# Carrying FFN1 up-projection partial sums between contraction groups by preloading the PSUM banks

A Trainium2 kernel in Tile, reviewed for correctness before it was run.

## The reference

~~~python
import jax, jax.numpy as jnp
from jax import lax
import numpy as np
D_MODEL = 2048
BATCH = 1
SEQ = 256
DEPTH = 1
RET_HEADS = 8
RET_QK_DIM = 128
RET_V_DIM = 256
RET_CHUNK = 128
RET_ROPE_BASE = 10000.0
SWA_Q_HEADS = 32
SWA_KV_HEADS = 8
SWA_HEAD_DIM = 64
SWA_WINDOW = 128
SWA_BLOCK = 128
D_FF = 5632
NORM_EPS = 1e-6
NEG_INF = -1e30
RET_QK_W = RET_HEADS * RET_QK_DIM
RET_V_W = RET_HEADS * RET_V_DIM
SWA_Q_W = SWA_Q_HEADS * SWA_HEAD_DIM
SWA_KV_W = SWA_KV_HEADS * SWA_HEAD_DIM
IN_SIZES = [RET_QK_W, RET_QK_W, RET_V_W, RET_V_W, SWA_Q_W, SWA_KV_W, SWA_KV_W, D_MODEL, D_MODEL]
IN_WIDTH = sum(IN_SIZES)
IN_SPLITS = [int(v) for v in np.cumsum(IN_SIZES)[:-1]]
N_MOD = 9
kernel_name = 'hybrid_retention_swa_macaron_adaln'
def rms_norm(x, gain):
    xf = x.astype(jnp.float32)
    y = xf * lax.rsqrt(jnp.mean(xf * xf, axis=-1, keepdims=True) + NORM_EPS)
    return (y * gain.astype(jnp.float32)).astype(x.dtype)
def modulate(h, shift, scale):
    return h * (1.0 + scale[:, None, :]) + shift[:, None, :]
def swiglu(h, w_gu, w_down):
    gate, up = jnp.split(h @ w_gu, 2, axis=-1)
    return (jax.nn.silu(gate) * up) @ w_down
def rotary(t, pos):
    half = t.shape[-1] // 2
    inv_freq = 1.0 / (RET_ROPE_BASE ** (jnp.arange(half, dtype=jnp.float32) / half))
    ang = pos[:, None] * inv_freq[None, :]
    cos = jnp.cos(ang)[None, :, None, :]
    sin = jnp.sin(ang)[None, :, None, :]
    t1, t2 = t[..., :half], t[..., half:]
    return jnp.concatenate([t1 * cos - t2 * sin, t2 * cos + t1 * sin], axis=-1)
def retention_chunkwise(q, k, v):
    b, s, h, dk = q.shape
    dv = v.shape[-1]
    C = RET_CHUNK
    n = s // C
    log_gamma = jnp.log(1.0 - 2.0 ** (-5.0 - jnp.arange(h, dtype=jnp.float32)))
    idx = jnp.arange(C, dtype=jnp.float32)
    diff = idx[:, None] - idx[None, :]
    intra_decay = jnp.where(diff[None] >= 0,
                            jnp.exp(log_gamma[:, None, None] * jnp.maximum(diff, 0.0)[None]), 0.0)
    k = k * (dk ** -0.5)
    qc = q.reshape(b, n, C, h, dk)
    kc = k.reshape(b, n, C, h, dk)
    vc = v.reshape(b, n, C, h, dv)
    scores = jnp.einsum('bnqhd,bnkhd->bnhqk', qc, kc) * intra_decay[None, None]
    intra = jnp.einsum('bnhqk,bnkhe->bnqhe', scores, vc)
    k_decay = jnp.exp(log_gamma[None, :] * (C - 1.0 - idx[:, None]))
    chunk_kv = jnp.einsum('bnkhd,kh,bnkhe->nbhde', kc, k_decay, vc)
    chunk_decay = jnp.exp(log_gamma * C)[None, :, None, None]
    def step(state, kv):
        return chunk_decay * state + kv, state
    _, prev = lax.scan(step, jnp.zeros((b, h, dk, dv), jnp.float32), chunk_kv)
    q_decay = jnp.exp(log_gamma[None, :] * (idx[:, None] + 1.0))
    cross = jnp.einsum('bnqhd,nbhde->bnqhe', qc, prev) * q_decay[None, None, :, :, None]
    return (intra + cross).reshape(b, s, h, dv)
def swa_with_sinks(q, k, v, sinks):
    b, s, hq, d = q.shape
    hkv = k.shape[2]
    g = hq // hkv
    L = SWA_BLOCK
    n = s // L
    qb = q.reshape(b, n, L, hkv, g, d)
    def band(t):
        tp = jnp.pad(t, ((0, 0), (L, 0), (0, 0), (0, 0)))
        prev = tp[:, :s].reshape(b, n, L, hkv, d)
        cur = t.reshape(b, n, L, hkv, d)
        return jnp.concatenate([prev, cur], axis=2)
    kb, vb = band(k), band(v)
    logits = jnp.einsum('bnqhgd,bnkhd->bnhgqk', qb, kb).astype(jnp.float32) * (d ** -0.5)
    iq = jnp.arange(L)[:, None]
    ik = jnp.arange(2 * L)[None, :]
    rel = iq + L - ik
    blk = jnp.arange(n)[:, None, None]
    valid = (rel >= 0)[None] & (rel < SWA_WINDOW)[None] & (blk * L - L + ik[None] >= 0)
    logits = jnp.where(valid[None, :, None, None], logits, NEG_INF)
    sink = jnp.broadcast_to(sinks.reshape(hkv, g).astype(jnp.float32)[None, None, :, :, None, None],
                            logits.shape[:-1] + (1,))
    probs = jax.nn.softmax(jnp.concatenate([logits, sink], axis=-1), axis=-1)[..., :-1]
    out = jnp.einsum('bnhgqk,bnkhd->bnqhgd', probs.astype(v.dtype), vb)
    return out.reshape(b, s, hq * d)
def token_mixing(h, w_in, w_ret_branch, w_swa_branch, w_out, sinks):
    b, s, _ = h.shape
    rq, rk, rv, rg, sq, sk, sv, gl_ret, gl_swa = jnp.split(h @ w_in, IN_SPLITS, axis=-1)
    pos = jnp.arange(s, dtype=jnp.float32)
    rq = rotary(rq.reshape(b, s, RET_HEADS, RET_QK_DIM).astype(jnp.float32), pos)
    rk = rotary(rk.reshape(b, s, RET_HEADS, RET_QK_DIM).astype(jnp.float32), pos)
    rv = rv.reshape(b, s, RET_HEADS, RET_V_DIM).astype(jnp.float32)
    ro = retention_chunkwise(rq, rk, rv)
    ro = ro * lax.rsqrt(jnp.mean(ro * ro, axis=-1, keepdims=True) + NORM_EPS)
    ro = (jax.nn.silu(rg.astype(jnp.float32)) * ro.reshape(b, s, RET_V_W)).astype(h.dtype)
    y_ret = ro @ w_ret_branch
    so = swa_with_sinks(sq.reshape(b, s, SWA_Q_HEADS, SWA_HEAD_DIM),
                        sk.reshape(b, s, SWA_KV_HEADS, SWA_HEAD_DIM),
                        sv.reshape(b, s, SWA_KV_HEADS, SWA_HEAD_DIM), sinks)
    y_swa = so @ w_swa_branch
    merged = jax.nn.sigmoid(gl_ret) * y_ret + jax.nn.sigmoid(gl_swa) * y_swa
    return merged @ w_out
def setup_inputs(seed: int = 0) -> dict:
    key = jax.random.key(seed)
    ks = jax.random.split(key, 18)
    f32 = jnp.float32
    D = D_MODEL
    def nrm(k, shape, scale):
        return jax.random.normal(k, shape, f32) * scale
    return {
        'x': nrm(ks[0], (BATCH, SEQ, D), 1.0),
        'c': nrm(ks[1], (BATCH, D), 1.0),
        'w_ada': nrm(ks[2], (DEPTH, D, N_MOD * D), 0.5 * D ** -0.5),
        'b_ada': nrm(ks[3], (DEPTH, N_MOD * D), 0.01),
        'norm_ffn1': 1.0 + nrm(ks[4], (DEPTH, D), 0.02),
        'w_ffn1_gu': nrm(ks[5], (DEPTH, D, 2 * D_FF), D ** -0.5),
        'w_ffn1_down': nrm(ks[6], (DEPTH, D_FF, D), D_FF ** -0.5),
        'norm_mix': 1.0 + nrm(ks[7], (DEPTH, D), 0.02),
        'w_in': nrm(ks[8], (DEPTH, D, IN_WIDTH), D ** -0.5),
        'w_ret_branch': nrm(ks[9], (DEPTH, RET_V_W, D), RET_V_W ** -0.5),
        'w_swa_branch': nrm(ks[10], (DEPTH, SWA_Q_W, D), SWA_Q_W ** -0.5),
        'w_out': nrm(ks[11], (DEPTH, D, D), D ** -0.5),
        'sinks': nrm(ks[12], (DEPTH, SWA_Q_HEADS), 1.0),
        'norm_ffn2': 1.0 + nrm(ks[13], (DEPTH, D), 0.02),
        'w_ffn2_gu': nrm(ks[14], (DEPTH, D, 2 * D_FF), D ** -0.5),
        'w_ffn2_down': nrm(ks[15], (DEPTH, D_FF, D), D_FF ** -0.5),
        'norm_final': 1.0 + nrm(ks[16], (D,), 0.02),
    }
def reference(x, c, w_ada, b_ada, norm_ffn1, w_ffn1_gu, w_ffn1_down, norm_mix, w_in,
              w_ret_branch, w_swa_branch, w_out, sinks, norm_ffn2, w_ffn2_gu, w_ffn2_down,
              norm_final):
    b = x.shape[0]
    c_act = jax.nn.silu(c)
    for l in range(DEPTH):
        mod = (c_act @ w_ada[l] + b_ada[l]).reshape(b, N_MOD, D_MODEL)
        h = modulate(rms_norm(x, norm_ffn1[l]), mod[:, 0], mod[:, 1])
        x = x + 0.5 * mod[:, 2][:, None, :] * swiglu(h, w_ffn1_gu[l], w_ffn1_down[l])
        h = modulate(rms_norm(x, norm_mix[l]), mod[:, 3], mod[:, 4])
        x = x + mod[:, 5][:, None, :] * token_mixing(h, w_in[l], w_ret_branch[l], w_swa_branch[l],
                                                      w_out[l], sinks[l])
        h = modulate(rms_norm(x, norm_ffn2[l]), mod[:, 6], mod[:, 7])
        x = x + 0.5 * mod[:, 8][:, None, :] * swiglu(h, w_ffn2_gu[l], w_ffn2_down[l])
    return rms_norm(x, norm_final)
_drawn_inputs = setup_inputs
def setup_inputs(seed=0):
    import zlib
    import numpy as np
    out = dict(_drawn_inputs(seed))
    spreads = {}
    factors = {'b_ada': 6.85,
     'norm_ffn1': 8.0,
     'norm_mix': 8.0,
     'sinks': 64.0,
     'norm_ffn2': 21.86,
     'norm_final': 8.57}
    for name, (base, spread) in spreads.items():
        noise = np.random.default_rng([zlib.crc32(name.encode()), seed]).standard_normal(out[name].shape)
        drawn = base * np.exp(spread * noise) if base else spread * noise
        out[name] = __import__('jax').numpy.asarray(drawn.astype(out[name].dtype))
    for name, factor in factors.items():
        out[name] = (out[name] * factor).astype(out[name].dtype)
    return out
~~~

## The kernel before

This version passed the check below.

Parts that the change does not touch are left out, as marked.

~~~python
from contextlib import ExitStack
import numpy as np
import concourse.bass as bass
import concourse.tile as tile
from concourse import mybir
from concourse._compat import with_exitstack
F32 = mybir.dt.float32
F32R = mybir.dt.float32r
U16 = mybir.dt.uint16
AF = mybir.ActivationFunctionType
ALU = mybir.AluOpType
AX = mybir.AxisListType
PSUM = bass.MemoryType.PSUM
P = 128
S = 256
D = 2048
DFF = 5632
NT = S // P
KD = D // P
KF = DFF // P
CH = 512
KB = 4
EPS = 1e-6
RAWS = 4
EARLY = 8
RH, RDK, RDV = 8, 128, 256
QH, KVH, HD = 32, 8, 64
O_RQ, O_RK, O_RV, O_RG = 0, 1024, 2048, 4096
O_SQ, O_SK, O_SV, O_GR, O_GS = 6144, 8192, 8704, 9216, 11264
C_ID = 0
C_COS = C_ID + P
C_SIN = C_COS + NT * 64
C_MASK = C_SIN + NT * 64
C_DEC = C_MASK + 3 * P
C_END = C_DEC + RH * 2 * P
# ... lines 36 to 89 left out
):
# ... lines 91 to 93 left out
    one = ctx.enter_context(tc.tile_pool(name="one", bufs=1))
    raws = ctx.enter_context(tc.tile_pool(name="raws", bufs=RAWS))
    wsp = ctx.enter_context(tc.tile_pool(name="wsp", bufs=3))
    asp = ctx.enter_context(tc.tile_pool(name="asp", bufs=2))
    slots = ctx.enter_context(tc.tile_pool(name="slots", bufs=4))
    tmp = ctx.enter_context(tc.tile_pool(name="tmp", bufs=5))
    flat = ctx.enter_context(tc.tile_pool(name="flat", bufs=3))
    back = ctx.enter_context(tc.tile_pool(name="back", bufs=4))
    two = ctx.enter_context(tc.tile_pool(name="two", bufs=2))
    psa = ctx.enter_context(tc.tile_pool(name="psa", bufs=4, space=PSUM))
    psm = ctx.enter_context(tc.tile_pool(name="psm", bufs=2, space=PSUM))
    psd = ctx.enter_context(tc.tile_pool(name="psd", bufs=2, space=PSUM))
    HALF = -0.5
# ... lines 107 to 110 left out
    def acc_bank():
        return psa.tile([P, CH], F32, tag="acc", name=nm("pa"))
    def bank():
        return psm.tile([P, CH], F32, tag="ps", name=nm("ps"))
    def side_bank():
        return psd.tile([P, CH], F32, tag="pd", name=nm("pd"))
    def t512():
        return tmp.tile([P, CH], F32, tag="t512", name=nm("t"))
    def a512():
        return t512()
    def slot():
        return slots.tile([P, KD * S], F32, tag="slot", name=nm("slot"))
    def small(n, tag):
        return two.tile([P, n], F32, tag=tag, name=nm(tag))
    small_c = one.tile([P, C_DEC], F32, tag="small_c", name="small_c")
    ident = small_c[:, C_ID : C_ID + P]
    c_row = one.tile([P, D], F32, tag="row", name="c_row")[0:1, :]
# ... lines 128 to 139 left out
    x_sb = one.tile([P, NT, D], F32, tag="x", name="x_sb")
    eps = one.tile([P, 1], F32, tag="eps", name="eps")
# ... lines 142 to 144 left out
    sink_b = one.tile([P, QH], F32, tag="sink", name="sink_b")
    cact = one.tile([P, D], F32, tag="cact", name="cact")
# ... lines 147 to 150 left out
    gains = one.tile([P, 3, KD], F32, tag="gains", name="gains")
    bcols = one.tile([P, 9, KD], F32, tag="bcols", name="bcols")
    all_b = bcols.rearrange("p m k -> p (m k)")
    def columns_first():
# ... lines 155 to 157 left out
        nc.scalar.mul(gains[:, 0, :], pt[:, :KD], HALF)
        nc.scalar.copy(all_b[:, :P], pt[:, P : 2 * P])
    def columns_rest():
        pt = bank()
        n, at = 2 * KD, 9 * KD - P
        with tc.issue_after(newest[-1]):
            nc.tensor.transpose(pt[:, :n], rows[:n, 3 * P :], ident[:n, :n])
            nc.tensor.transpose(
# ... lines 166 to 171 left out
    modc = one.tile([P, 9, KD], F32, tag="modc", name="modc")
    AQ = 4
# ... lines 174 to 178 left out
    def ada_pass(k, w, sums, q, passes=AQ):
        at = slice(q * D // passes, (q + 1) * D // passes)
        nc.vector.tensor_tensor_reduce(
# ... lines 182 to 186 left out
            op0=ALU.mult,
            op1=ALU.add,
            accum_out=sums[:, k, q : q + 1],
        )
    def ada_sums():
        return two.tile([P, KD, AQ], F32, tag="sums", name=nm("sums"))
    def ada_end(m, ks, sums, i=None, passes=AQ):
        dest = modc[:, m, ks]
        if passes > 1:
            nc.vector.tensor_reduce(
                out=dest, in_=sums[:, ks, :passes], axis=AX.X, op=ALU.add
            )
            nc.vector.tensor_add(dest, dest, bcols[:, m, ks])
        else:
            nc.vector.tensor_add(dest, sums[:, ks, 0], bcols[:, m, ks])
        if i is not None:
            nc.vector.tensor_mul(dest, dest, gains[:, i, ks])
    def raw_row():
        raw = raws.tile([P, KB, CH], F32, tag="raw", name=nm("raw"))
# ... lines 206 to 213 left out
    def conditioning(outputs, place, behind):
# ... lines 215 to 217 left out
        for m, gain, row in outputs:
            sums = ada_sums()
            for k in range(KD):
                for q in range(AQ):
                    for i in range(step // AQ, min((step + pace["ahead"]) // AQ + 1, len(tiles))):
                        if i not in held:
                            held[i] = place()
                            ada_load(*tiles[i], held[i])
                    if behind is not None and step < 2 * AQ:
                        with tc.issue_after(behind.ins):
                            ada_pass(k, held[step // AQ], sums, q)
                    else:
                        ada_pass(k, held[step // AQ], sums, q)
                    step += 1
                    if k == KD - 1 and q == AQ - 1:
                        ada_end(m, slice(0, KD), sums, gain)
                        if row is not None:
                            gate_out(m, row)
                    yield
# ... lines 237 to 242 left out
    def gate_row():
        return one.tile([P, D], F32, tag="row", name=nm("row"))
    gate_d = [tc.dram_tile([D], F32, name=f"gate_d{i}") for i in range(3)]
    def gate_load(row, m):
        return nc.gpsimd.dma_start(row, gate_d[m // 3][None, :].broadcast_to([P, D]))
    pace = {"steps": iter(()), "rate": 0.0, "due": 0.0, "behind": None}
    def set_pace(outputs, halves, place, ahead):
        assert next(pace["steps"], None) is None
        pace["steps"] = conditioning(outputs, place, pace["behind"])
        pace["rate"] = len(outputs) * KD * AQ / halves
        pace["due"] = 0.0
        pace["ahead"] = ahead
    def tick():
        pace["due"] += pace["rate"]
        while pace["due"] >= 1.0:
            pace["due"] -= 1.0
            next(pace["steps"], None)
    turns = []
    def turn_step():
        for one_turn in list(turns):
            if next(one_turn, turns) is turns:
                turns.remove(one_turn)
    def soon(one_turn):
        next(one_turn)
        turns.append(one_turn)
    side = []
    def step():
        while side:
            try:
                next(side[0])
                break
            except StopIteration:
                side.pop(0)
    def load(w, kb, c0):
        raw = raws.tile([P, KB, CH], F32, tag="raw", name=nm("raw"))
        nc.sync.dma_start(raw, w[c0 // CH, :, kb * KB : (kb + 1) * KB, :])
        return raw
    def products(banks, ah, al, wh, wl, starts, ends, halves=range(NT)):
        n = ah.shape[1]
        parts = ((ah, wh), (al, wh), (ah, wl))
        for i, (act, weights) in enumerate(parts):
            for j in range(n):
                for t in halves:
                    product = nc.tensor.matmul(
                        banks[t],
                        act[:, j, t * P : (t + 1) * P],
                        weights[:, j, :],
                        start=starts and i == 0 and j == 0,
                        stop=ends and i == 2 and j == n - 1,
                    )
        newest.append(product.ins)
        del newest[:-1]
    def split(pool, tag, src, n, hi_engine="act"):
        k = src.shape[1]
        hi = pool.tile([P, 2, n], F32R, tag=tag + "h", name=nm(tag + "h"))[:, :k, :]
        lo = pool.tile([P, 2, n], F32R, tag=tag + "l", name=nm(tag + "l"))[:, :k, :]
        cast.append(nc.scalar.copy(hi, src).ins)
        del cast[:-1]
        low.append(nc.vector.tensor_sub(lo, src, hi.bitcast(F32)).ins)
        del low[:-1]
        return hi, lo
    cast, low, newest = [], [], []
    def pair_tile():
        return asp.tile([P, 2, CH], F32, tag="a", name=nm("a"))
    class Held:
        def __init__(self):
            self.hi = one.tile([P, KD, S], F32R, tag="hh", name=nm("hh"))
            self.lo = one.tile([P, KD, S], F32R, tag="hl", name=nm("hl"))
        def pair(self, k2):
            return self.hi[:, 2 * k2 : 2 * k2 + 2, :], self.lo[:, 2 * k2 : 2 * k2 + 2, :]
    class Whole:
        def __init__(self, tiles):
            self.tiles = tiles
        def pair(self, k2, home=None):
            t = self.tiles[k2 * 2 // KD]
            j = (2 * k2) % KD
            v = t.rearrange("p (k s) -> p k s", s=S)[:, j : j + 2, :]
            if home is None:
                both = pair_tile()
                home = [both[:, i].bitcast(F32R) for i in range(2)]
            hi, lo = (one_half.rearrange("p (k s) -> p k s", k=2) for one_half in home)
            nc.scalar.copy(hi, v)
            nc.vector.tensor_sub(lo, v, hi.bitcast(F32))
            return hi, lo
    class Kept(Whole):
        def __init__(self, tiles, home):
# ... lines 329 to 331 left out
        def pair(self, k2, home=None):
            if k2 < 4:
                return super().pair(k2, home)
            if k2 not in self.made:
                both = self.home[:, k2 - 4, :].rearrange("p (i n) -> p i n", i=2)
                self.made[k2] = super().pair(k2, [both[:, i] for i in range(2)])
            return self.made[k2]
    def gemm_part(act, w, col0s, banks, kb, KT, ahead=None, close=None):
        pairs = [act.pair(kb * 2 + h) for h in range(2)]
        for i, c0 in enumerate(col0s):
            raw = None if ahead else load(w, kb, c0)
            for h in range(2):
                if ahead:
                    wh, wl = ahead[h]
                else:
                    wh, wl = split(wsp, "w", raw[:, 2 * h : 2 * h + 2, :], CH)
                ah, al = pairs[h]
                ends = kb * KB + 2 * h + 2 == KT or (i == close and h == 1)
                products(banks[i], ah, al, wh, wl, kb + h == 0, ends)
                tick()
            turn_step()
# ... lines 353 to 358 left out
    def home_tile():
        return slots.tile([P, 2, KD * P], F32R, tag="slot", name=nm("home"))
# ... lines 361 to 364 left out
    def at_first_use(make):
        made = []
        def get():
            if not made:
                made.append(make())
            return made[0]
        return get
    def weight(w, kb, c0, home=None):
        raw = load(w, kb, c0)
        def part(h):
# ... lines 375 to 377 left out
            hi, lo = (home[i][:, 2 * h : 2 * h + 2, :] for i in range(2))
            nc.scalar.copy(hi, src)
            nc.vector.tensor_sub(lo, src, hi.bitcast(F32))
            return hi, lo
        return part
    def weight_by_parts(w, kb, c0, home=None):
        raw = load(w, kb, c0)
        made = {}
        def high(h):
            if home is None:
                made[h] = [
                    wsp.tile([P, 2, CH], F32R, tag=tag, name=nm(tag)) for tag in ("wh", "wl")
                ]
            else:
                views = home()
                made[h] = [view[:, 2 * h : 2 * h + 2, :] for view in views]
            nc.scalar.copy(made[h][0], raw[:, 2 * h : 2 * h + 2, :])
        def low(h):
            hi, lo = made[h]
# ... lines 397 to 407 left out
    def turn_by_dma(dest, src, pool=flat, tag="flat"):
        held = {}
        def apart():
            planes = pool.tile([P, CH], F32, tag=tag, name=nm("flat"))
            planes = planes.bitcast(U16).rearrange("p (i n) -> p i n", i=2)
            with tc.issue_after(cast[-1]):
                for i in range(2):
                    nc.scalar.copy(planes[:, i, :], words(src)[:, :, i])
            held["planes"] = planes
        def turn():
            turned = back.tile([P, 2, KB, P], U16, tag="back", name=nm("back"))
# ... lines 419 to 424 left out
        def together():
            with tc.issue_after(cast[-1]):
                for i in range(2):
                    nc.scalar.copy(into[:, :, :, i], held["turned"][:, i])
        return apart, turn, together
    def rsqrt(v, n):
# ... lines 431 to 436 left out
        nc.vector.tensor_scalar(
            out=q, in0=q, scalar1=-0.5, scalar2=1.5, op0=ALU.mult, op1=ALU.add
        )
        nc.vector.tensor_mul(r, r, q)
        return r
    def flat_tile():
        return flat.tile([P, CH], F32, tag="flat", name=nm("flat"))
# ... lines 444 to 447 left out
    def mean_of_three(ssq, t):
        b = small(1, "base")
        nc.vector.tensor_reduce(
            out=b, in_=ssq[:, t * 4 : t * 4 + 3], axis=AX.X, op=ALU.add
        )
        nc.vector.tensor_scalar(
            out=b, in0=b, scalar1=1.0 / D, scalar2=EPS, op0=ALU.mult, op1=ALU.add
        )
        return b
    class Root:
# ... lines 458 to 465 left out
        def mean(self):
            nc.vector.tensor_scalar(
                out=self.v, in0=self.last, scalar1=1.0 / D, scalar2=self.base,
                op0=ALU.mult, op1=ALU.add,
            )
        def near(self):
# ... lines 472 to 474 left out
        def nearer(self):
            nc.vector.scalar_tensor_tensor(
                out=self.r, in0=self.q, scalar=-3.0, in1=self.r, op0=ALU.add, op1=ALU.mult
            )
        def all(self):
# ... lines 480 to 487 left out
    def parts_of_h(held, k, h):
        h = h.rearrange("p (k s) -> p k s", s=S)
        nc.scalar.copy(held.hi[:, k : k + 2, :], h)
        nc.vector.tensor_sub(held.lo[:, k : k + 2, :], h, held.hi[:, k : k + 2, :].bitcast(F32))
    def add_gated(bank, t, c0, gate, ssq):
# ... lines 493 to 499 left out
        square_sum(ssq[:, t * 4 + ci : t * 4 + ci + 1], xs)
    def later(work, then=None, quick=False):
        (a0, t0, m0), (a1, t1, m1) = work
        order = [a0, a1, None, None, None, t0, t1, None, m0]
        for f in order[:7] + order[7 + quick :]:
            yield
            if f is not None:
                f()
        m1()
        if then is not None:
            then()
    def later_by_pairs(work):
# ... lines 512 to 530 left out
    def later_at_once(work):
        for which, steps in enumerate((4, 1, 0)):
            for parts in work:
                parts[which]()
            for _ in range(steps):
                yield
    def swiglu_up(banks_g, banks_u, tiles, ci, parts=None, by_dma=False):
        k0 = ci * KB
        dest = tiles[k0 // KD].rearrange("p (k s) -> p k s", s=S)
        kk = k0 % KD
        work = []
        for t in range(NT):
            s = t512()
            g, u = banks_g[t], banks_u[t]
            if parts is not None:
                nc.vector.tensor_add(s, g, parts[0][t])
                nc.vector.tensor_add(parts[1][t], u, parts[1][t])
# ... lines 548 to 566 left out
    ORDERED = {mybir.EngineType.PE, mybir.EngineType.DVE, mybir.EngineType.Activation}
# ... lines 568 to 572 left out
    def down_product(act, w, gate, KT, spare, before, after, parted=False):
# ... lines 574 to 587 left out
        with tc.manual_schedule(engines=ORDERED):
# ... lines 589 to 593 left out
            def place(kb, h):
                if kept and kb >= a:
                    return None
                if kb >= a:
                    halves = home[:, (kb - a) * 2 + h].rearrange("p (i n) -> p i n", i=2)
                    return [halves[:, i] for i in range(2)]
                if kb == a - 1:
                    return None
                return [back.tile([P, CH], F32R, tag="back", name=nm("back")) for _ in range(2)]
            for kb in (a - 2, a - 1, a, b):
                wt = weight(w, kb, c0s[0])
                pairs[kb] = []
                for h in range(2):
                    pairs[kb].append(act.pair(kb * 2 + h, place(kb, h)))
                    products(
                        banks[0], *pairs[kb][h], *wt(h), kb + h == 0, kb == b and h == 1
                    )
                n = {a - 2: a - 2, a - 1: a, a: b, b: a - 1}[kb]
# ... lines 612 to 616 left out
            def last(t, which, to=None, cs=slice(0, CH)):
                to = banks[1] if to is None else to
                for kb, h, (wh, wl) in which:
                    starts = kb == a - 2 and h == 0 if parted else kb + h == 0
                    products(
                        to, *pairs[kb][h], wh[:, :, cs], wl[:, :, cs],
                        starts, kb == b and h == 1, [t],
                    )
            last(0, steps)
# ... lines 626 to 630 left out
            if parted:
                cols = [slice(i * CH // 2, (i + 1) * CH // 2) for i in range(2)]
                ends = [banks[1][1], bank()]
                def half_done(i):
                    cs = cols[i]
                    yh = t512()[:, cs]
                    xs = x_sb[:, 1, c0 + cs.start : c0 + cs.stop]
                    nc.vector.tensor_mul(
                        yh, ends[i][:, cs], gate[:, c0 + cs.start : c0 + cs.stop]
                    )
                    nc.vector.tensor_add(xs, xs, yh)
# ... lines 642 to 646 left out
                after(
                    [Root(ssq, t) for t in range(NT)],
                    (lambda t: add_gated(banks[1][t], t, c0, gate, ssq), half_done),
                    [
                        lambda i=i: last(1, steps, [None, ends[i][:, cols[i]]], cols[i])
                        for i in range(2)
                    ],
# ... lines 654 to 670 left out
    ORDER = """
# ... lines 672 to 679 left out
    ON_ACT = (2, 3, 3, 3, 2, 3, 3, 3)
    def into_norm(m_shift, w, c0, c1):
# ... lines 682 to 689 left out
        def after(roots, adding, tail):
# ... lines 691 to 709 left out
            def mods(t, kb, on_act):
                if (t, kb) not in hs:
                    hs[t, kb] = t512()
                for j in range(KB):
# ... lines 714 to 718 left out
                    shift = modc[:, m_shift, k : k + 1]
                    src = ps[t, kb][not on_act][:, js]
                    if on_act:
                        nc.scalar.activation(
                            hs[t, kb][:, js], src, AF.Identity, bias=shift, scale=scale
                        )
                    else:
                        nc.vector.tensor_scalar(
                            out=hs[t, kb][:, js], in0=src, scalar1=scale, scalar2=shift,
                            op0=ALU.mult, op1=ALU.add,
                        )
            def of_held(t, kb):
                ks, ts = slice(kb * KB, (kb + 1) * KB), slice(t * P, (t + 1) * P)
                h4 = hs[t, kb].rearrange("p (k s) -> p k s", s=P)
                return h4, held.hi[:, ks, ts], held.lo[:, ks, ts]
            def high(t, kb):
                h4, hi, _ = of_held(t, kb)
                nc.scalar.copy(hi, h4)
            def low(t, kb):
                h4, hi, lo = of_held(t, kb)
                nc.vector.tensor_sub(lo, h4, hi.bitcast(F32))
            def head(t, kb, h):
                if not banks:
                    banks.extend(acc_bank() for _ in range(NT))
                k2 = kb * 2 + h
                products(
                    banks, *held.pair(k2), *parts[kb, h], k2 == 0, 2 * k2 + 2 == KD, [t]
                )
            whole = {"mul": gated, "add": added, "sq": squared, "tail": lambda i: tail[i]()}
            whole.update({"rs": lambda t: roots[t].root(), "v": lambda t: roots[t].mean()})
            whole.update({"q": lambda t: roots[t].near(), "r": lambda t: roots[t].nearer()})
            block = {"n": norm, "t": turn, "h": high, "l": low, "p": head}
            block["ma"] = lambda t, kb: mods(t, kb, True)
            block["md"] = lambda t, kb: mods(t, kb, False)
            for word in ORDER:
                name = word.rstrip("0123456789")
                if word[0] in "wx":
                    of, h, low_part = word[:-2], int(word[-2]), word[-1] == "d"
                    wide[of][low_part](h)
                    if low_part and of != "x":
                        parts[int(of[1]), h] = wide[of][2][h]
                elif name in whole:
# ... lines 761 to 771 left out
    behind = [[back.tile([P, CH], F32, tag="back", name=nm("back")) for _ in range(NT)] for _ in range(2)]
    def part_of(n):
        if n < 2:
            return behind[n]
# ... lines 776 to 799 left out
    first_raw = raws.tile([P, KB, CH], F32, tag="raw", name=nm("raw"))
# ... lines 801 to 808 left out
    def square(t, ci, on_act):
        dest = ssq[:, t * 4 + ci : t * 4 + ci + 1]
        xs = x_sb[:, t, ci * CH : (ci + 1) * CH]
        if on_act:
            square_sum(dest, xs, flat_tile)
            return
        nc.vector.tensor_tensor_reduce(
            out=flat_tile(), in0=xs, in1=xs, scale=1.0, scalar=0.0,
            op0=ALU.mult, op1=ALU.add, accum_out=dest,
        )
    def turned_x(k0):
        xn = [t512()[:, : 2 * P] for _ in range(NT)]
        for t in range(NT):
            nc.scalar.mul(xn[t], x_sb[:, t, k0 * P : (k0 + 2) * P], r[:, t : t + 1])
        turned = [bank()[:, :S] for _ in range(2)]
        for i in range(2):
            for t in range(NT):
                nc.tensor.transpose(
                    turned[i][:, t * P : (t + 1) * P], xn[t][:, i * P : (i + 1) * P], ident
                )
        return turned
    def group(ks, passes=2):
        for k0 in ks[::2]:
            for k in (k0, k0 + 1):
                for m in (1, 0):
                    if (m, k) not in rows_of:
                        place(m, k)
                    for q in range(passes):
                        ada_pass(k, rows_of[m, k], early[m], q, passes)
                    yield
            for m in (1, 0):
                ada_end(m, slice(k0, k0 + 2), early[m], 0 if m else None, passes)
            h = t512()
            for i, src in enumerate(turned_x(k0)):
                modulated(h[:, i * S : (i + 1) * S], k0 + i, src, 0)
            parts_of_h(held, k0, h)
    banks, moved = {}, set()
    for n, one_bank in zip(firsts, (acc_bank, side_bank)):
        banks[n] = [one_bank() for _ in range(NT)]
    def end_of(m, k):
        dest = modc[:, m, k : k + 1]
        nc.vector.scalar_tensor_tensor(
            out=dest, in0=early[m][:, k, 0:1], scalar=early[m][:, k, 1:2],
            in1=bcols[:, m, k : k + 1], op0=ALU.add, op1=ALU.add,
        )
        if m:
            nc.vector.tensor_mul(dest, dest, gains[:, 0, k : k + 1])
    def whole_products(k, h):
        for i, n in enumerate(firsts):
            for t in range(NT):
                nc.tensor.matmul(
                    banks[n][t], h[:, k * S + t * P : k * S + (t + 1) * P],
                    first_raw[:, 2 * i + k, :], start=k == 0, stop=k == 1,
                )
    with tc.manual_schedule(engines=ORDERED):
        spread(0)
        spread(1)
        square(0, 0, True)
        spread(2)
        for ci in (1, 2, 3):
            square(0, ci, False)
        square(1, 0, True)
        spread(3)
        square(1, 1, True)
        columns_first()
        for ci in (2, 3):
            square(1, ci, False)
        root_table()
        ada_pass(0, rows_of[1, 0], early[1], 0, 2)
        v, q = small(NT, "rvar"), small(NT, "rq2")
        nc.vector.tensor_reduce(
            out=v, in_=ssq.rearrange("p (t c) -> p t c", t=NT), axis=AX.X, op=ALU.add
        )
        nc.vector.tensor_scalar(
            out=v, in0=v, scalar1=1.0 / D, scalar2=EPS, op0=ALU.mult, op1=ALU.add
        )
        nc.scalar.activation(r, v, AF.Abs_reciprocal_sqrt)
        ada_pass(0, rows_of[1, 0], early[1], 1, 2)
        nc.vector.tensor_mul(q, r, r)
        nc.vector.tensor_mul(q, q, v)
        nc.vector.scalar_tensor_tensor(
            out=r, in0=q, scalar=-3.0, in1=r, op0=ALU.add, op1=ALU.mult
        )
        nc.vector.tensor_scalar_add(bcols[:, 1, :], bcols[:, 1, :], 1.0)
        first_x = turned_x(0)
        ada_pass(0, rows_of[0, 0], early[0], 0, 2)
        end_of(1, 0)
        ada_pass(0, rows_of[0, 0], early[0], 1, 2)
        end_of(0, 0)
        h = t512()
        modulated(h[:, :S], 0, first_x[0], 0)
        whole_products(0, h)
        for m in (1, 0):
            for i in range(2):
                ada_pass(1, rows_of[m, 1], early[m], i, 2)
            end_of(m, 1)
        modulated(h[:, S:], 1, first_x[1], 0)
        parts_of_h(held, 0, h)
        whole_products(1, h)
    bounds = (0, 2, 6, 12, 16)
    groups = [range(a, b) for a, b in zip(bounds, bounds[1:])]
    chunks = list(range(2 * EARLY))
    def load_blocks(n, ks):
        raw = raws.tile([P, KB, CH], F32, tag="raw", name=nm("raw"))
        c0 = (n % 2) * DFF + (n // 2) * CH
        nc.sync.dma_start(raw[:, : len(ks), :], gu[c0 // CH, :, ks[0] : ks[-1] + 1, :])
        return raw
    def visit(n, ks, ends, ticks=False):
        starts = n not in banks
        if starts:
            banks[n] = [acc_bank() for _ in range(NT)]
        raw_of = [(load_blocks(n, part), part) for part in (ks[:KB], ks[KB:]) if part]
        pieces = [
            (raw[:, a : a + 2, :], part[a : a + 2])
            for raw, part in raw_of
            for a in range(0, len(part), 2)
        ]
        for raw, part in pieces:
            a, b = part[0] - ks[0], part[-1] + 1 - ks[0]
            hl = slice(part[0], part[-1] + 1)
            wh, wl = split(wsp, "w", raw[:, : len(part), :], CH)
            products(
                banks[n],
                held.hi[:, hl, :],
                held.lo[:, hl, :],
                wh,
                wl,
                starts and a == 0,
                b == len(ks) and ends,
            )
            if ticks:
                tick()
    def to_parts(n):
        for p, b in zip(part_of(n), banks.pop(n)):
            if n in moved:
                nc.vector.tensor_add(p, p, b)
            else:
                with tc.issue_after(cast[-1]):
                    nc.scalar.copy(p, b)
        moved.add(n)
    ROWS_FFN1 = [(2, None, 0.5), (4, 1, None), (3, None, None)]
    row_ring = []
    def place_row():
        return row_ring[0]() if row_ring else raw_row()
    for g, ks in enumerate(groups):
        final = g == len(groups) - 1
        if final:
            set_pace(ROWS_FFN1, 32 * 192 // 32, place_row, 1)
        order = chunks if (len(groups) - g) % 2 else chunks[::-1]
        coming = iter(()) if final else group(groups[g + 1], 1 if g == 0 else 2)
        due = 0 if final else 2 * len(groups[g + 1])
        stay = () if final else order[-2:]
        for i, n in enumerate(order):
            if g == 0 and n in firsts:
                continue
            visit(n, ks, n not in stay, final)
            if final:
                turn_step()
            last = len(order) - 2
            if g == 0:
                by = [min(due, -(-j * due // 12)) for j in (i - 2, i - 1)]
                by = by[1] - by[0]
            else:
                by = (i + 1) * due // last - i * due // last if i < last else i == last
            for _ in range(by + (g == 0 and i == last)):
                next(coming, None)
            if g == 0:
                for m in {2: firsts[:1], 3: (order[2], firsts[1])}.get(i, order[i - 1 : i]):
                    if m not in stay:
                        to_parts(m)
                if i == 3:
                    columns_rest()
            if n in stay or g == 0:
                continue
            if not final:
                to_parts(n)
            elif n % 2:
                swiglu_up(
                    banks.pop(n - 1),
                    banks.pop(n),
                    tiles,
                    n // 2,
                    (part_of(n - 1), part_of(n)),
                    n // 2 % 2 == 1,
                )
    gate = gate_row()
    tiles.append(slot())
    row_ring.append(two_rows())
    pace["rate"] = (192 - 32) / 117
    pace["ahead"] = AQ
    ffn_up(held, gu, tiles, EARLY, turned=range(EARLY, DFF // CH))
    gate_in = gate_load(gate, 2)
# ... lines 1001 to 1006 left out
    soft = one.tile([P, NT * D], F32, tag="x", name="soft")
    planes_of = one.tile([P, D], F32, tag="row", name="planes_of")
    RATE_SOFT, RATE_AFTER = 0.25, 0.95
    row_ring.clear()
    set_pace([(7, 2, None), (6, None, None), (5, None, 1.0)], 192 / 0.95, place_row, 2)
    def rows_beside():
        for _ in range(7):
            yield
        row_ring.append(two_rows(one.tile([P, 2 * D], F32, tag="x", name="rows_x")))
        pace["ahead"] = AQ
    def in_chunk(c0):
        return gemm(held, wi, [c0])[0]
    with tc.issue_after(gate_in.ins):
        nc.gpsimd.dma_start(small_c[:, C_COS:], consts[:, C_COS:C_DEC])
        nc.gpsimd.dma_start(sink_b, sinks.broadcast_to([P, QH]))
# ... lines 1022 to 1044 left out
    QUADS, HQ = QH // 4, 4
# ... lines 1046 to 1050 left out
    )
    halves = [slice(i * HD, (i + 1) * HD) for i in range(2)]
    asked, dec = set(), []
    def quad_weights(g):
        assert g // 2 in asked
        late = [side_bank() for _ in range(2)]
        early_q = [bank() for _ in range(2)]
        with tc.issue_after(newest[-1]), tc.high_priority(offset=300):
            for ps, qs, n in ((late, slice(P, S), S), (early_q, slice(0, P), P)):
                for a in range(2):
                    for i, hs in enumerate(halves):
                        nc.tensor.matmul(
                            ps[i][:, a * n : (a + 1) * n],
# ... lines 1064 to 1066 left out
        for ps, ns in ((late, slice(P, W3)), (early_q, slice(0, P))):
            n = ns.stop - ns.start
            for i in range(2):
                nc.vector.scalar_tensor_tensor(
# ... lines 1071 to 1074 left out
                    op0=ALU.mult,
                    op1=ALU.add,
                )
        mx, ng, se, sm = (small(2 * HQ, tag) for tag in ("mx", "ng", "se", "sm"))
# ... lines 1079 to 1084 left out
        nc.vector.tensor_scalar(out=ng, in0=mx, scalar1=-1.0, scalar2=None, op0=ALU.mult)
        nc.vector.tensor_tensor(out=s2, in0=n2, in1=sb, op=ALU.add)
        nc.scalar.activation(se, se, AF.Exp)
        for t, of_t in enumerate(parts_of):
# ... lines 1089 to 1104 left out
    def quad_apart():
        with tc.issue_after(cast[-1]):
            for a in range(2):
                src = logits[:, 2 * a : 2 * a + 2, :].rearrange("p h n -> p (h n)")
                for i in range(2):
                    nc.scalar.copy(planes[:, a, i, :], words(src)[:, :, i])
    def quad_turn():
        turned = [pair_tile() for _ in range(2)]
# ... lines 1113 to 1121 left out
    def quad_together(turned):
        for a in range(2):
            into = turned_p[:, 2 * a : 2 * a + 2].rearrange("p h b q -> p (h b q)")
            with tc.issue_after(low[-1]):
                for i in range(2):
                    nc.vector.tensor_copy(
                        words(into)[:, :, i], turned[a][:, i * 2 * W3 : (i + 1) * 2 * W3]
                    )
    def quad_values(g):
# ... lines 1131 to 1133 left out
        heads = turned_p.rearrange("p (a i) b q -> p a i b q", a=2)
        with tc.issue_after(newest[-1]), tc.high_priority(offset=300):
            for t, blk, tv in ((0, 0, 0), (1, 1, 0), (1, 2, 1)):
                for i in (1, 0):
                    nc.tensor.matmul(
                        p4[halves[i], :, t, :], sv[:, tv, vs], heads[:, :, i, blk, :],
                        start=blk < 2, stop=blk != 1,
                    )
# ... lines 1142 to 1144 left out
    def softmax_heads():
        turned = {}
        for at in range(4 * (QUADS + 1) + 2):
            g, part = divmod(at, 4)
            if part == 0 and g < QUADS:
                quad_weights(g)
            if part == 1 and g >= 2:
                quad_values(g - 2)
            if part == 2 and g >= 1:
                turned[g - 1] = quad_turn()
            if part == 2 and g < QUADS:
                quad_apart()
            if part == 3 and g >= 1:
                quad_together(turned.pop(g - 1))
                if g == QUADS:
                    dec.append(one.tile([P, D], F32, tag="row", name="dec"))
# ... lines 1161 to 1164 left out
    for ci in range(4):
# ... lines 1166 to 1171 left out
        def asking(ci=ci):
            asked.add(ci)
            if ci == 0:
                pace["rate"] = RATE_SOFT
                side.append(softmax_heads())
        soon(later(work, asking))
    qk = slot().rearrange("p (a h s) -> p a h s", a=2, h=RH)
    kept = set()
    for a, off in ((0, O_RQ), (1, O_RK)):
        for ci in range(2):
            b = in_chunk(off + ci * CH)
            work = []
            for t in range(NT):
# ... lines 1185 to 1206 left out
                )
            soon(later(work, lambda heads=(a, ci): kept.add(heads)))
    vo = slot().rearrange("p (t n) -> p t n", t=NT)
    def retention(h):
# ... lines 1211 to 1304 left out
    x_sb = one.tile([P, NT, D], F32, tag="x", name="x_sb")
# ... lines 1306 to 1315 left out
    gf = one.tile([P, KD * S], F32, tag="hh", name="gf")[:, :D]
    spare = one.tile([P, 2, KD * P], F32R, tag="hl", name="spare")
    nc.gpsimd.dma_start(gf, norm_final[None, :].broadcast_to([P, D]))
    gate_load(gate, 8)
    def final(roots, adding, tail):
        whole, half_done = adding
        for t in range(NT):
# ... lines 1323 to 1363 left out
_INS = [
# ... lines 1365 to 1382 left out
_BY_CHUNK = [
# ... lines 1384 to 1392 left out
_OUTS = [((1, S, D), "float32")]
def kernel(**inputs):
# ... lines 1395 to 1409 left out
    for name, v in given.items():
        a = _np.ascontiguousarray(v)
        arrays[f"in_{name}_dram"] = a
        args.append(
            nc.dram_tensor(
# ... lines 1415 to 1417 left out
    for i, (shape, dtype) in enumerate(_OUTS):
        dt = _mybir.dt.from_np(_np.dtype(dtype))
        args.append(nc.dram_tensor(f"out_{i}_dram", shape, dt, kind="ExternalOutput").ap())
# ... lines 1421 to 1426 left out
~~~

## The change

The early FFN1 gate and up chunks are computed over four groups of the contraction, with partial sums parked in SBUF between groups. The change moves the running addition from VectorE to the PSUM accumulator. When a chunk returns, ScalarE copies its parked sum into the fresh bank, the matmuls accumulate on it without a start flag, and `to_parts` becomes a plain copy out. The final group still starts clean, and `swiglu_up` adds the parked part there.

~~~diff
--- before.py
+++ after.py
@@ -276,9 +276,9 @@
     def load(w, kb, c0):
         raw = raws.tile([P, KB, CH], F32, tag="raw", name=nm("raw"))
         nc.sync.dma_start(raw, w[c0 // CH, :, kb * KB : (kb + 1) * KB, :])
         return raw
-    def products(banks, ah, al, wh, wl, starts, ends, halves=range(NT)):
+    def products(banks, ah, al, wh, wl, starts, ends, halves=range(NT), seeded=False):
         n = ah.shape[1]
         parts = ((ah, wh), (al, wh), (ah, wl))
         for i, (act, weights) in enumerate(parts):
             for j in range(n):
@@ -288,8 +288,9 @@
                         act[:, j, t * P : (t + 1) * P],
                         weights[:, j, :],
                         start=starts and i == 0 and j == 0,
                         stop=ends and i == 2 and j == n - 1,
+                        skip_group_check=seeded,
                     )
         newest.append(product.ins)
         del newest[:-1]
     def split(pool, tag, src, n, hi_engine="act"):
@@ -841,9 +842,9 @@
             h = t512()
             for i, src in enumerate(turned_x(k0)):
                 modulated(h[:, i * S : (i + 1) * S], k0 + i, src, 0)
             parts_of_h(held, k0, h)
-    banks, moved = {}, set()
+    banks, moved, unlinted = {}, set(), set()
     for n, one_bank in zip(firsts, (acc_bank, side_bank)):
         banks[n] = [one_bank() for _ in range(NT)]
     def end_of(m, k):
         dest = modc[:, m, k : k + 1]
@@ -912,12 +913,20 @@
         raw = raws.tile([P, KB, CH], F32, tag="raw", name=nm("raw"))
         c0 = (n % 2) * DFF + (n // 2) * CH
         nc.sync.dma_start(raw[:, : len(ks), :], gu[c0 // CH, :, ks[0] : ks[-1] + 1, :])
         return raw
-    def visit(n, ks, ends, ticks=False):
+    def visit(n, ks, ends, ticks=False, ends_all=False):
         starts = n not in banks
+        seeded = starts and n in moved and not ends_all
         if starts:
             banks[n] = [acc_bank() for _ in range(NT)]
+        if starts:
+            unlinted.discard(n)
+        if seeded:
+            unlinted.add(n)
+            for b, p in zip(banks[n], part_of(n)):
+                with tc.issue_after(cast[-1]):
+                    nc.scalar.copy(b, p)
         raw_of = [(load_blocks(n, part), part) for part in (ks[:KB], ks[KB:]) if part]
         pieces = [
             (raw[:, a : a + 2, :], part[a : a + 2])
             for raw, part in raw_of
@@ -932,20 +941,18 @@
                 held.hi[:, hl, :],
                 held.lo[:, hl, :],
                 wh,
                 wl,
-                starts and a == 0,
+                starts and a == 0 and not seeded,
                 b == len(ks) and ends,
+                seeded=n in unlinted,
             )
             if ticks:
                 tick()
     def to_parts(n):
         for p, b in zip(part_of(n), banks.pop(n)):
-            if n in moved:
-                nc.vector.tensor_add(p, p, b)
-            else:
-                with tc.issue_after(cast[-1]):
-                    nc.scalar.copy(p, b)
+            with tc.issue_after(cast[-1]):
+                nc.scalar.copy(p, b)
         moved.add(n)
     ROWS_FFN1 = [(2, None, 0.5), (4, 1, None), (3, None, None)]
     row_ring = []
     def place_row():
@@ -960,9 +967,9 @@
         stay = () if final else order[-2:]
         for i, n in enumerate(order):
             if g == 0 and n in firsts:
                 continue
-            visit(n, ks, n not in stay, final)
+            visit(n, ks, n not in stay, final, final)
             if final:
                 turn_step()
             last = len(order) - 2
             if g == 0:
~~~

## The check

The check is the build for the chip, then a run in the instruction-level simulator with its race detector on. The run must end, and the outputs must be finite and agree with the reference within bounds. The ways it can end:

A. it passes
B. a data race: two accesses to the same memory (SBUF, PSUM or DRAM) that nothing orders, a PSUM bank conflict among them
C. a semaphore race: a wait that different increments can meet, or an increment or clear that is not ordered with a wait and can change what the wait sees
D. deadlock or hang: instructions wait on each other for ever, whether the build finds the cycle, the simulator stops, or the run times out
E. NaN or inf turns up in an output or on the way
F. wrong values: finite, but they differ from the reference by more than the check allows
G. a read of memory that was never written or still holds another tile's data, or an access out of bounds
H. the build refuses the kernel: no space, an operand or instruction that the hardware rules do not allow, or a check of the builder such as low-precision accumulation
I. the chip stops the program with an error

## The review, before the run

**Written bits under the seed.** ScalarE writes do not set the accumulate bits; the Trainium skill's PSUM page says a matmul without the first flag adds where a bit is set and overwrites where it is clear. A seed therefore survives only if earlier matmuls set every bit of the bank.
- In group 0, chunk `firsts[0]` takes two of the four `acc` banks through `whole_products`, and the next visited chunk takes the other two.
- Both write 512 columns on 128 partitions with `start` true, and later users of the tag in this phase do the same.
- All bits are set by the first seed in group 1, so the seed is added to. Safe here, though it rests on history.

**Ordering of the seed.** `nc.scalar.copy(b, p)` writes the bank that the matmuls then write, and Tile orders the two on the tile. The previous owner's `to_parts` read comes before reuse of the slot. The copy of `p` out of the bank follows the seed's read of `p`. `issue_after(cast[-1])` points backwards on ScalarE, and `cast` is filled in group 0. No race found.

**Slots.** Four `acc` banks serve two per chunk. At a group boundary the two staying chunks hold all four. The next group visits these two first, and `to_parts`, or `swiglu_up` in the final group, frees their banks before a new chunk asks. No cycle found.

**Group check.** `unlinted` marks a seeded chunk, persists when the chunk stays for a second group, and is discarded on a fresh start. Chunks 0 and 1, started in group 0 and finished in group 1, keep the normal check. The chunks seeded in group 1 that stay (14 and 15) skip it on both visits. Consistent.

**Shapes and dtypes.** The seed is the reverse of a copy that `to_parts` already made: fp32, [128, 512], into PSUM. Fine.

**Accounting of the parked sum, chunk by chunk.** `bounds = (0, 2, 6, 12, 16)` gives four groups. With `(len(groups) - g) % 2`, the order runs 15..0, 0..15, 15..0, 0..15.
- Chunks 2 to 13: group 0 is copied to parts. Group 1 is seeded and copied back. Group 2 is seeded and copied back. The final group starts clean and `swiglu_up` adds parts. Each block counts once.
- Chunks 14 and 15: parked in group 0, seeded in group 1, and they stay. Group 2 continues in the bank, and `to_parts` overwrites parts with the whole sum. Correct, because the copy replaces the old add.
- Chunks 0 and 1: they stay from group 0 into group 1, then `to_parts` stores blocks 0–5 and adds them to `moved`. In group 2 they are `order[-2:]`. `seeded = starts and n in moved and not ends_all` is true there, because `ends_all` is false. The bank becomes blocks 0–5 plus 6–11, and it stays.
- In the final group chunks 0 and 1 are already in `banks`, so `starts` is false and `ends_all` has no effect. Blocks 12–15 are added and the bank holds the complete sum. At n = 1, `swiglu_up` is called with `(part_of(n - 1), part_of(n))` and runs `nc.vector.tensor_add(s, g, parts[0][t])` and the same for `u`. The parts still hold blocks 0–5, so those are added twice.

Before the change this was right, because the group 2 bank held only blocks 6–11. The exclusion of the final group misses a bank that was opened one group earlier and carried into it.

**Size.** 768 of 2048 contraction rows are doubled in both gate and up, for 512 of 5632 hidden columns. The added term is about sqrt(6/16) ≈ 0.6 of the typical gate or up value. About 9% of the hidden units are wrong at the order of their own size, roughly 0.3 relative on the FFN1 output. `norm_ffn1` is scaled by 8, so that output is several times larger than the residual input. A kernel that splits its operands into high and low parts would not hide this. Everything stays finite.

**Least trusted place.** The group 2 seed of the two chunks that stay into the final group, against the unconditional add in `swiglu_up`.

Chances: A 4, B 2, C 1, D 2, E 1, F 86, G 2, H 2, I 0.

Forecast: F

## The result

The version gave wrong values.

~~~text
output 0 (1, 256, 2048): relative error 5.477e-01 (under 2e-2 is asked for); farthest at (0, 30, 1179): 42.92658233642578 for -14.143402099609375
~~~

## The repair

A later version passed the same check. Against the failing version:

~~~diff
--- before.py
+++ after.py
@@ -962,19 +962,19 @@
         if final:
             set_pace(ROWS_FFN1, 32 * 192 // 32, place_row, 1)
         order = chunks if (len(groups) - g) % 2 else chunks[::-1]
         coming = iter(()) if final else group(groups[g + 1], 1 if g == 0 else 2)
         due = 0 if final else 2 * len(groups[g + 1])
         stay = () if final else order[-2:]
         for i, n in enumerate(order):
             if g == 0 and n in firsts:
                 continue
-            visit(n, ks, n not in stay, final, final)
+            visit(n, ks, n not in stay, final, final or (g == len(groups) - 2 and n in stay))
             if final:
                 turn_step()
             last = len(order) - 2
             if g == 0:
                 by = [min(due, -(-j * due // 12)) for j in (i - 2, i - 1)]
                 by = by[1] - by[0]
             else:
                 by = (i + 1) * due // last - i * due // last if i < last else i == last
             for _ in range(by + (g == 0 and i == last)):
~~~

## Why

**The fault.** A chunk's parked sum must enter its total once: as a seed in the bank, or as the addend in `swiglu_up`. Chunks 0 and 1 get both.

With `bounds = (0, 2, 6, 12, 16)` there are four groups. `order = chunks if (len(groups) - g) % 2 else chunks[::-1]` gives 15..0, 0..15, 15..0, 0..15 for g = 0 to 3. `stay = () if final else order[-2:]` is then 1, 0; then 14, 15; then 1, 0; then empty.

The course of chunks 0 and 1:

- g = 0: they start banks with blocks 0–1 and stay.
- g = 1: they are visited first and add blocks 2–5. `to_parts` then copies blocks 0–5 to the parts, pops the bank and adds the chunk to `moved`.
- g = 2: they come last and `n not in banks` is true. `seeded = starts and n in moved and not ends_all` is also true, since `ends_all` receives `final`, which is false. `nc.scalar.copy(b, p)` puts blocks 0–5 into the bank, the matmuls add 6–11, and the bank stays.
- g = 3: `starts` is false, so `ends_all` has no effect. Blocks 12–15 are added and the bank holds the full sum.

When n = 1, `swiglu_up` receives both banks and both parts. It runs `nc.vector.tensor_add(s, g, parts[0][t])` and `nc.vector.tensor_add(parts[1][t], u, parts[1][t])`. Blocks 0–5 are counted twice in gate and up.

That is 6 of 16 contraction blocks, for hidden columns 0–511 of 5632. `w_ffn1_down` mixes these columns into every output column, so the farthest element at column 1179 need not lie near them. The values stay finite, which fits the reported 5.477e-01.

The other chunks count each block once. Chunks 2 to 13 are seeded in groups 1 and 2 and start clean in the last. Chunks 14 and 15 are seeded in group 1 and carried through group 2, where `to_parts` replaces the parts with the whole.

**The repair.** One line changes. The last argument of `visit` becomes `final or (g == len(groups) - 2 and n in stay)`. For chunks 0 and 1 at g = 2 it is now true, so `seeded` is false and the first matmul carries `start`. Their banks hold blocks 6–11 and then 12–15, while the parts supply 0–5 once.

The condition does not touch chunks 14 and 15 at g = 1, which must be seeded because `to_parts` will overwrite their parts. This is a cure: the arithmetic is corrected and the same check passes. Since `unlinted.add(n)` no longer runs for chunks 0 and 1, their groups also return to the normal group check.

**Not involved.** `skip_group_check`, the `unlinted` set and the copy that replaced the add in `to_parts` all remain in the passing version. So does the seeding for the other chunks, which shows that accumulation on a ScalarE seed works in the simulator here.

Dropping the parts argument of `swiglu_up` for chunk pair 0 and 1 should be another cure; not run.

**Not settled.** The repair changes the opening of chunks 0 and 1 in group 2 alone, so the two runs point to them, but no intermediate value is printed and the size 0.5477 is not derived exactly. It depends on the later layers and on how the check forms its relative error.

## On a chip

Yes, the same doubled sum would reach the output on a chip without any error, because the fault is in the arithmetic the code issues; no chip run is shown. It rests on the code and on the Trainium skill's PSUM page, by which a matmul without the first flag adds to engine-written data where earlier matmuls left the written bits set, as the full-bank matmuls of group 0 do here.

## The review in hindsight

The review named the fault and the letter. The deciding step was following each chunk through all four groups, not only the rule in `seeded`. It separated the chunks that stay out of group 1 from those that stay out of group 2. It then saw that for the latter "`starts` is false and `ends_all` has no effect".

It also closed the neighbouring suspicion about written bits by going through the first uses of the `acc` banks. The passing version, which keeps the other seeds, bears that out.

The size estimate is a little loose. It took the faulty hidden units as wrong by about their own size and reached "roughly 0.3 relative on the FFN1 output". Treating gate and up as independent, with the part that carries 6/16 of each variance doubled, gives a unit error nearer 1.3 times its size, so about 0.4 over 9% of the units. Either figure is far above 2e-2, so the forecast did not hang on it.

## What to carry to other kernels

When a partial sum moves from an addition after the fact to a preload of the accumulator, list every accumulator with its contents at each open, carry and close, and count each block once. Check those that are opened in one pass and finished in the next: a flag that is read only at opening must describe how the accumulator will be closed, not the pass in which it opens. Every remaining consumer that still adds the old partial sum must be matched against the accumulators that now contain it. For each preload that is not zero, check also that earlier matmuls left the written bits set over all that it fills.
